# A change to a kernel

A Trainium2 kernel in Tile. Each change is traced through the code before it is run; then its result is given, and at the end why.

## The inputs

From the reference program:

~~~python
D_MODEL = 1024
BATCH = 1
SEQ = 1024
DEPTH = 1
N_HEADS = 8
N_KV_HEADS = 2
HEAD_DIM = 64
ATTN_WIDTH = N_HEADS * HEAD_DIM
KV_WIDTH = N_KV_HEADS * HEAD_DIM
WINDOW = 128
ATTN_BLOCK = 128
CONV_CH = 512
CONV_WIDTH = 31
Q_END = ATTN_WIDTH
K_END = Q_END + KV_WIDTH
V_END = K_END + KV_WIDTH
CONV_END = V_END + 2 * CONV_CH
IN_WIDTH = CONV_END + 2 * D_MODEL
N_EXPERTS = 32
TOP_K = 4
D_EXPERT = D_MODEL
SWIGLU_ALPHA = 1.702
SWIGLU_LIMIT = 7.0
MOE_BLOCK = 128
LN_EPS = 1e-5
DEEPNORM_ALPHA = (2 * DEPTH) ** 0.25
DEEPNORM_BETA = (8 * DEPTH) ** -0.25
kernel_name = "hybrid_swa_sink_conformer_moe_deepnorm"
_drawn_inputs = setup_inputs
def setup_inputs(seed: int = 0) -> dict:
    key = jax.random.key(seed)
    ks = jax.random.split(key, 24)
    def nrm(k, shape, scale):
        return jax.random.normal(k, shape, jnp.float32) * scale
    x = nrm(ks[0], (BATCH, SEQ, D_MODEL), 1.0)
    col_scale = jnp.ones((IN_WIDTH,), jnp.float32).at[K_END:V_END].set(DEEPNORM_BETA)
    w_in = nrm(ks[1], (DEPTH, D_MODEL, IN_WIDTH), D_MODEL ** -0.5) * col_scale
    b_in = nrm(ks[2], (DEPTH, IN_WIDTH), 0.02)
    attn_sinks = nrm(ks[3], (DEPTH, N_HEADS), 0.5)
    w_attn_br = nrm(ks[4], (DEPTH, ATTN_WIDTH, D_MODEL), ATTN_WIDTH ** -0.5 * DEEPNORM_BETA)
    conv_w = nrm(ks[5], (DEPTH, CONV_WIDTH, CONV_CH), CONV_WIDTH ** -0.5)
    conv_b = nrm(ks[6], (DEPTH, CONV_CH), 0.02)
    conv_ln_g = 1.0 + nrm(ks[7], (DEPTH, CONV_CH), 0.02)
    conv_ln_b = nrm(ks[8], (DEPTH, CONV_CH), 0.02)
    w_conv_br = nrm(ks[9], (DEPTH, CONV_CH, D_MODEL), CONV_CH ** -0.5 * DEEPNORM_BETA)
    b_conv_br = nrm(ks[10], (DEPTH, D_MODEL), 0.02)
    w_o = nrm(ks[11], (DEPTH, D_MODEL, D_MODEL), D_MODEL ** -0.5 * DEEPNORM_BETA)
    ln1_g = 1.0 + nrm(ks[12], (DEPTH, D_MODEL), 0.02)
    ln1_b = nrm(ks[13], (DEPTH, D_MODEL), 0.02)
    w_router = nrm(ks[14], (DEPTH, D_MODEL, N_EXPERTS), D_MODEL ** -0.5)
    b_router = nrm(ks[15], (DEPTH, N_EXPERTS), 0.01)
    w_up = nrm(ks[16], (DEPTH, N_EXPERTS, D_MODEL, 2 * D_EXPERT), D_MODEL ** -0.5)
    b_up = nrm(ks[17], (DEPTH, N_EXPERTS, 2 * D_EXPERT), 0.02)
    w_down = nrm(ks[18], (DEPTH, N_EXPERTS, D_EXPERT, D_MODEL), D_EXPERT ** -0.5 * DEEPNORM_BETA)
    b_down = nrm(ks[19], (DEPTH, N_EXPERTS, D_MODEL), 0.02)
    ln2_g = 1.0 + nrm(ks[20], (DEPTH, D_MODEL), 0.02)
    ln2_b = nrm(ks[21], (DEPTH, D_MODEL), 0.02)
    return {"x": x, "w_in": w_in, "b_in": b_in, "attn_sinks": attn_sinks, "w_attn_br": w_attn_br,
            "conv_w": conv_w, "conv_b": conv_b, "conv_ln_g": conv_ln_g, "conv_ln_b": conv_ln_b,
            "w_conv_br": w_conv_br, "b_conv_br": b_conv_br, "w_o": w_o, "ln1_g": ln1_g, "ln1_b": ln1_b,
            "w_router": w_router, "b_router": b_router, "w_up": w_up, "b_up": b_up,
            "w_down": w_down, "b_down": b_down, "ln2_g": ln2_g, "ln2_b": ln2_b}
def setup_inputs(seed=0):
    import zlib
    import numpy as np
    out = dict(_drawn_inputs(seed))
    spreads = {}
    factors = {'b_in': 5.049,
     'attn_sinks': 8.0,
     'conv_b': 5.464,
     'conv_ln_g': 7.29,
     'conv_ln_b': 8.0,
     'b_conv_br': 3.73,
     'b_router': 4.316,
     'b_up': 8.0,
     'b_down': 6.532,
     'ln2_g': 2.951,
     'ln2_b': 2.749}
    for name, (base, spread) in spreads.items():
        noise = np.random.default_rng([zlib.crc32(name.encode()), seed]).standard_normal(out[name].shape)
        drawn = base * np.exp(spread * noise) if base else spread * noise
        out[name] = jnp.asarray(drawn.astype(out[name].dtype))
    for name, factor in factors.items():
        out[name] = (out[name] * factor).astype(out[name].dtype)
    return out
~~~

## The kernel

This version passes the check below. Parts that the changes do not touch are left out, as marked.

~~~python
import math
from contextlib import ExitStack
import concourse.bass as bass
import concourse.tile as tile
from concourse import mybir
from concourse.masks import make_identity
from concourse._compat import with_exitstack
F32 = mybir.dt.float32
F32R = mybir.dt.float32r
BF16 = mybir.dt.bfloat16
I32 = mybir.dt.int32
U32 = mybir.dt.uint32
# ... lines 13 to 15 left out
PSUM = bass.MemoryType.PSUM
DRAM = bass.MemoryType.DRAM
P = 128
S = 1024
D = 1024
NB = 8
KC = 8
NE = 32
TOPK = 4
# ... lines 25 to 39 left out
NORD = 7
MID = 16
T_AT, RT, LOG, SEL = (18, 22), 2, 6, 9
TQ = 9
TA, TB, TC, TD, TE = 0, 2, 3, 7, 2
AHEAD = 6
BROW, BC, ACTB, XG = 2, 3, 3, 3
# ... lines 47 to 56 stand in the diff
                              ln1_b, w_router, b_router, w_up, b_up, w_down, b_down, ln2_g, ln2_b, out):
    nc = tc.nc
    x, w_in, b_in = x[0], w_in[0], b_in
    w_attn_br, w_conv_br, w_o = w_attn_br[0], w_conv_br[0], w_o[0]
    conv_w, w_router = conv_w[0], w_router[0]
    w_up, b_up, w_down, b_down = w_up[0], b_up[0], w_down[0], b_down[0]
    out = out[0]
    const = ctx.enter_context(tc.tile_pool(name="const", bufs=1))
    dram = ctx.enter_context(tc.tile_pool(name="dram", bufs=1, space=DRAM))
    ident = const.tile([P, P], F32, name="ident")
    make_identity(nc, ident)
    eps_t = const.tile([P, 1], F32, name="eps_t")
    nc.vector.memset(eps_t, EPS)
    hd = dram.tile([S + 3 * P, D], F32, name="hd")
    yd = dram.tile([S + 3 * P, D], F32, name="yd")
    bud = {w: dram.tile([NE, 2 * D], F32, name=f"bud{w}") for w in (P, 32)}
    xti = dram.tile([P, 2], I32, name="xti")
    tab = dram.tile([NE * TR, 2], F32, name="tab")
    def split(hi, lo, src):
        nc.scalar.activation(hi, src, AF.Copy)
        nc.vector.tensor_tensor(lo, src, hi.bitcast(F32), op=ALU.subtract)
# ... lines 78 to 81 left out
    def acc(name):
        return ps.tile([P, 512], F32, name=name, tag="acc", bufs=5)
    def trp(name):
        return ps.tile([P, 512], F32, name=name, tag="tr", bufs=3)
    class Expert:
        def __init__(self, pfx, cap, ev, idx, fast=True):
            self.pfx, self.cap, self.ev = pfx, cap, ev
            self.m, self.gi, self.si = idx
            full, rest = divmod(cap, P)
            self.full = full
            self.blocks = [(P, i * P) for i in range(full)]
            c = full * P
            for w in (64, 32):
                if rest & w:
# ... lines 96 to 101 stand in the diff
            self.xg, self.x = {}, {}
            self.act = {}
            self.aT = {}
            self.ys = {}
            self.brow = {}
        def t(self, tag, name, shape, dt=F32, bufs=2):
            return mo.tile(list(shape), dt, name=f"{self.pfx}{name}", tag=tag, bufs=bufs)
        def fetch(self, row=None):
            if row is None:
                row = self.ev(nc.gpsimd) * TR
            for i, (w, c) in enumerate(self.blocks):
                for g in range(P // w):
                    nc.gpsimd.dma_start(self.m[g * w:(g + 1) * w, i, :], tab[bass.ds(row + c, w), :])
        def indices(self):
            r = slice(0, self.nb)
            nc.vector.tensor_copy(self.gi[:, r], self.m[:, r, 0])
            for i, (w, c) in enumerate(self.blocks):
                if w < P:
                    nc.vector.tensor_scalar(self.si[:, i:i + 1], self.m[:, i, 0:1], float(P // w),
                                            (g32 if w == 32 else g64), op0=ALU.mult, op1=ALU.add)
        def gather(self, i):
            w = self.blocks[i][0]
            xg = self.xg[i] = self.t("xg", f"xg{i}", [P, D], bufs=XG)
            nc.gpsimd.indirect_dma_start(out=xg[:w, :], out_offset=None, in_=hd[:, :],
                                         in_offset=bass.IndirectOffsetOnAxis(ap=self.gi[:w, i:i + 1], axis=0))
        def x_T(self, i):
            w = self.blocks[i][0]
            if w == P and self.split:
                self.x[i] = tuple(self.t(f"x{a}{w}", f"x{a}{i}", [P, KC, w], F32R) for a in "hl")
# ... lines 131 to 133 left out
            for k0 in range(0, KC, n):
                t = trp(f"{self.pfx}xt{i}{k0}")
                for k in range(n):
                    nc.tensor.transpose(t[:, k * w:(k + 1) * w], self.xg[i][:w, (k0 + k) * P:(k0 + k + 1) * P],
                                        ident[:w, :w])
# ... lines 139 to 141 left out
                else:
                    nc.scalar.activation(self.x[i][0][:, k0:k0 + n, :], tv, AF.Copy)
        def load(self, s):
            ev = self.ev()
            self.raw[s], self.held[s] = [], []
            for h in range(2):
                raw = self.wslot(s, f"w{s}{h}")
                if s < 8:
                    v, k = s // 4, 2 * (s % 4) + h
                    src = w_up[bass.ds(ev, 1), k * P:(k + 1) * P, v * S:(v + 1) * S]
                else:
                    src = w_down[bass.ds(ev, 1), (s - 8) * 256:(s - 7) * 256, :].rearrange(
                        "e (p j) n -> p (e j) n", j=2)[:, h, :]
                nc.sync.dma_start(raw, src)
                self.raw[s].append(raw)
        def wslot(self, s, name, dt=F32):
            early = [j for j in wfree if (j in wraw) == (name[0] == "w")]
            i = early[0] if early else wfree[0]
            wfree.remove(i)
            wraw.discard(i)
            self.held[s].append(i)
            return mo.tile([P, D], dt, name=f"{self.pfx}{name}", tag=f"W{i}", bufs=1)
        def split_w(self, s, h):
            if self.split:
# ... lines 166 to 168 left out
                if not self.keep:
                    wraw.add(self.held[s][0])
                    wfree.append(self.held[s].pop(0))
                self.hi.setdefault(s, []).append(hi)
                self.lo.setdefault(s, []).append(lo)
        def load_row(self, u):
            if any(w == P for w, c in self.blocks):
                row = self.brow[u] = self.t("brow", f"br{u}", [1, 512], bufs=BROW)
                nc.gpsimd.dma_start(row, bud[P][bass.ds(self.ev(nc.gpsimd), 1), u * 512:(u + 1) * 512])
        def load_bias(self, v):
            for i, (w, c) in enumerate(self.blocks):
                if w < P:
                    ng = P // w
                    bg = self.bias[v, i] = self.t(f"bg{w}", f"bg{i}{v}", [P, 8 * w])
                    src = bud[P if w == 64 else 32][bass.ds(self.ev(nc.gpsimd), 1), v * S:(v + 1) * S].rearrange(
                        "e (g n) -> e g n", g=ng)
                    for g in range(ng):
                        nc.gpsimd.dma_start(bg[g * w:(g + 1) * w], src[:, g].to_broadcast([w, 8 * w]))
        def bias_of(self, u):
            if u in self.brow:
                bc = self.t("bc", f"bc{u}", [P, 512], bufs=BC)
                nc.gpsimd.partition_broadcast(bc, self.brow.pop(u))
                for i, (w, c) in enumerate(self.blocks):
                    if w == P:
                        self.bias[u // 2, i, u % 2] = bc
        def mm(self, s, before=None, between=None):
            if s < 8 and s % 4 == 0 or s == 8:
                self.acc = [[acc(f"{self.pfx}{'d' if s == 8 else 'u'}{s}{i}{h}") for h in range(2 if w == P else 1)]
                            for i, (w, c) in enumerate(self.blocks)]
            raw, hi, lo = self.raw.pop(s), self.hi.pop(s, None), self.lo.pop(s, None)
            order = list(range(self.nb))[::-1 if s % 2 else 1]
            for n, i in enumerate(order):
                w, c = self.blocks[i]
                if between and n and s % 2 == 0 and w < P and self.blocks[order[n - 1]][0] == P:
                    between()
                    between = None
                if before:
# ... lines 206 to 212 stand in the diff
                        terms = [(lhs[0], hi[kk]), (lhs[0], lo[kk]), (lhs[1], hi[kk])]
# ... lines 214 to 220 stand in the diff
                    else:
                        for j, (a, b) in enumerate(terms):
                            for g in range(ng):
                                if s < 8 and w == 32:
                                    rhs = b.rearrange("p (a f b t) -> p a b f t", a=2, b=2, t=2)[:, g // 2, g % 2]
                                else:
                                    rhs = b[:, g * 8 * w:(g + 1) * 8 * w]
                                nc.tensor.matmul(self.acc[i][0][g * w:(g + 1) * w, :8 * w], a[:, k, :], rhs,
                                                 start=st and j == 0, stop=sp and j == len(terms) - 1)
            wfree.extend(self.held.pop(s))
            return between
        def swiglu(self, v, i, h=0):
            w = self.blocks[i][0]
# ... lines 234 to 237 left out
            nc.vector.tensor_tensor(tt, self.acc[i][h][:, :n], self.bias[(v, i, h) if w == P else (v, i)], op=ALU.add)
            sg = self.t("sg", f"sg{v}{i}{h}", [P, n // 2])
            nc.scalar.activation(sg, tt[:, 0::2], AF.Sigmoid, scale=SWA)
# ... lines 241 to 245 left out
        def swiglus(self, v):
            for i, (w, c) in reversed(list(enumerate(self.blocks))):
                for h in range(2 if w == P else 1):
                    self.swiglu(v, i, h)
        def act_T(self, v, i):
            w = self.blocks[i][0]
            if v == 0:
                if w == P and self.split:
                    self.aT[i] = tuple(self.t(f"a{a}{w}", f"a{a}{i}", [P, KC, w], F32R) for a in "hl")
                else:
                    self.aT[i] = (self.t(f"ah{w}", f"ar{i}", [P, KC, w]),)
            t = trp(f"{self.pfx}aT{i}{v}")
            nq = w // 32
            k0 = 4 * v
            av = self.act[v, i].rearrange("p (g f j) -> p g j f", f=P, j=min(w // 32, 2))
            for q in range(nq):
                nc.tensor.transpose(t[:, q * P:(q + 1) * P], av[:, q // 2, q % 2, :] if w == P else av[:, 0, q, :],
                                    ident)
# ... lines 264 to 266 left out
            else:
                tv = t[:, :nq * P].rearrange("p (k t) -> p k t", t=w)
                dst = [a[:, k0:k0 + 4, :] for a in self.aT[i]]
            if len(dst) == 2:
                split(dst[0], dst[1], tv)
            else:
                nc.scalar.activation(dst[0], tv, AF.Copy)
# ... lines 274 to 280 stand in the diff
        def scatter(self):
            for i, (w, c) in enumerate(self.blocks):
                ix = self.gi[:, i:i + 1]
                if w < P or i:
                    ix = self.si[:, i:i + 1]
                if w == P and i:
                    nc.gpsimd.tensor_copy(ix, self.gi[:, i:i + 1])
                s = nc.gpsimd.indirect_dma_start(out=yd.rearrange("t (c d) -> (t c) d", c=P // w),
                                                 out_offset=bass.IndirectOffsetOnAxis(ap=ix, axis=0),
                                                 in_=self.ys.pop(i), in_offset=None, compute_op=ALU.add)
                if self.full > 1 and w == P:
                    tc.declare_no_dep(s.ins, group=f"add{self.pfx}", reason="a token has one slot of an expert")
                    tc.add_to_no_dep_group(f"add{self.pfx}", s.ins)
    with ExitStack() as dctx:
        dn = dctx.enter_context(tc.tile_pool(name="dn", bufs=1))
        wctx = ExitStack()
        wp = wctx.enter_context(tc.tile_pool(name="wp", bufs=2))
        ps = dctx.enter_context(tc.tile_pool(name="ps", bufs=1, space=PSUM))
        dctx.enter_context(tc.manual_schedule())
        def slot(tag, name, dt=F32, shape=(P, S)):
            return dn.tile(list(shape), dt, name=name, tag=tag)
        def mmps(name):
            return ps.tile([P, 512], F32, name=name, tag="mm", bufs=3)
        def tmp(name, shape=(P, S)):
            return wp.tile(list(shape), F32, name=name, tag="tmp", bufs=4)
# ... lines 306 to 330 left out
        def in_cols(*cols):
            n = P // len(cols)
            return [((slice(None), slice(None), slice(i * n, (i + 1) * n)),
                     w_in[:, c0:c0 + n].rearrange("(k p) n -> p k n", p=P)) for i, c0 in enumerate(cols)]
        U = []
        xin = []
        def load_x(b):
            t = slot(f"O{b}", f"xin{b}")
            nc.sync.dma_start(t, x[b * P:(b + 1) * P, :])
            xin.append(t)
        QM = dn.tile([P, KC, S], F32, name="qkv", tag="QM")
# ... lines 342 to 356 left out
        def post_q(c):
            def post(h, sl, t):
                nc.scalar.activation(Q[c][:, sl], t, AF.Identity, bias=bq[:, c:c + 1])
            return post
        def post_k(h, sl, t):
            nc.scalar.activation(KT[:, sl], t, AF.Identity, bias=bin_c(4))
        vf = []
        def post_v(h, sl, t):
            if h == 0:
                vf.append(tmp("v"))
            nc.scalar.activation(vf[0][:, sl], t, AF.Identity, bias=bin_c(5))
        A, SG = [], {}
        def post_ug(c):
            def post(h, sl, t):
                if h == 0:
                    SG[c] = tmp(f"sg{c}")
                nc.scalar.activation(SG[c][:, sl], t, AF.Sigmoid, bias=bin_c(10 + c))
# ... lines 374 to 379 left out
        GT, M, GB = {}, [], {}
        def post_ga(c):
            def post(h, sl, t):
                if h == 0:
                    GT[c] = tmp(f"gt{c}")
                nc.scalar.activation(GT[c][:, sl], t, AF.Sigmoid, bias=bin_c(14 + c))
            return post
        def post_ya(c):
            def post(h, sl, t):
                if not M:
                    M.append(dn.tile([P, KC, S], F32, name="merged", tag="QM"))
                nc.vector.tensor_tensor(M[0][:, c, sl], t, GT[c][:, sl], op=ALU.mult)
            return post
        def post_gb(c):
            def post(h, sl, t):
                if h == 0:
                    GB[c] = slot(f"O{c}", f"gb{c}")
                nc.scalar.activation(GB[c][:, sl], t, AF.Sigmoid, bias=bin_c(22 + c))
# ... lines 398 to 406 left out
        U.append(Unit("uk", in_cols(Q_END), KC, X, post_k))
        U.append(Unit("uvv", in_cols(K_END), KC, X, post_v))
        for c in range(4):
            U.append(Unit(f"ug{c}", in_cols(V_END + 512 + c * P), KC, X, post_ug(c)))
            U.append(Unit(f"uv{c}", in_cols(V_END + c * P), KC, X, post_uv(c)))
            if c == 0:
                for q in range(4):
                    U.append(Unit(f"uq{q}", in_cols(q * 64, (q + 4) * 64), KC, X, post_q(q)))
# ... lines 415 to 420 left out
        for c in range(KC):
            U.append(Unit(f"gb{c}", in_cols(C_END + D + c * P), KC, X, post_gb(c)))
        for c in range(KC):
            U.append(Unit(f"yb{c}", [(slice(None), w_conv_br[:, cols(c)].rearrange("(c p) n -> p c n", p=P))], 4,
                          lambda: (ZH, ZL), post_yb(c)))
        def ahead(i):
            if i + 2 < len(U):
                U[i + 2].load()
            if i + 1 < len(U):
                U[i + 1].split()
        def run_unit(i, mid=None, hooks={}):
            ahead(i)
# ... lines 433 to 453 left out
        for c in range(4):
            a = slot(f"A{c}", f"a{c}", shape=(P, PAD + S))
            nc.gpsimd.memset(a[:, :PAD], 0.0)
            A.append(a)
# ... lines 458 to 465 left out
        for t in (hd, yd):
            for i in range(3):
                nc.gpsimd.dma_start(t[S + i * P:S + (i + 1) * P, :], zt)
# ... lines 469 to 471 left out
        nc.gpsimd.iota(it[:, :, 0], pattern=[[1, tq]], base=S, channel_multiplier=0,
# ... lines 473 to 476 left out
        nc.vector.tensor_copy(swap[:, 0:64], ident[:, 64:128])
        nc.vector.tensor_copy(swap[:, 64:128], ident[:, 0:64])
        def columns():
            t = ps.tile([P, 512], F32, name="pcol_ps", tag="o", bufs=1)
            nc.tensor.transpose(t[:, :50], prow, ident[:50, :50])
# ... lines 482 to 549 left out
        def scores(b, cs=(0, 2)):
            k0, W = keys(b)
# ... lines 552 to 569 left out
        def softmax(b):
            k0, W = keys(b)
# ... lines 572 to 579 left out
            for j in range(8):
                nc.scalar.activation(sc[j][:, :W], sc[j][:, :W], AF.Exp, bias=nm[:, j:j + 1],
                                     accum_out=dsum[:, j:j + 1])
            DS[b] = es, dsum
        def normalise(b):
            k0, W = keys(b)
# ... lines 586 to 741 left out
        M = M[0]
        wctx.close()
        wp = dctx.enter_context(tc.tile_pool(name="wp2", bufs=2, reuse_waits="tile"))
        rt = ctx.enter_context(tc.tile_pool(name="rt", bufs=1, side="right", reuse_waits="tile"))
        LG = []
        for i, ap in enumerate((ln1_g, ln1_b)):
            row = slot(f"C{i}", f"lrow{i}", shape=(1, D))
            nc.sync.dma_start(row, ap)
            bc = slot(f"A{i}", f"lbc{i}")
# ... lines 751 to 763 left out
        before = rt.tile([P, P], BF16, name="before")
        nc.gpsimd.memset(before, 1.0)
        nc.gpsimd.affine_select(before, before, pattern=[[1, P]], compare_op=ALU.is_gt, fill=0.0, base=0,
# ... lines 767 to 769 left out
        IDX = (rt.tile([P, NE, 4, 2], F32, name="slt"), rt.tile([P, NE, 4], I32, name="gi"),
               rt.tile([P, NE, 4], I32, name="si"))
# ... lines 772 to 776 left out
        for c in sorted(set(CAPS)):
            i, n = CAPS.index(c), CAPS.count(c)
            nc.gpsimd.memset(capr[:, i:i + n], float(c))
        id4 = wp.tile([P, NE], F32, name="id4", tag="id4", bufs=1)
        nc.gpsimd.tensor_copy(id4, ident[:, 0:NE])
        for g in range(1, P // NE):
            nc.gpsimd.tensor_tensor(id4, id4, ident[:, g * NE:(g + 1) * NE], op=ALU.add)
        ida = wp.tile([P, P], F32, name="ida", tag="ida", bufs=1)
        nc.gpsimd.tensor_scalar(ida, ident, ALPHA, None, op0=ALU.mult)
# ... lines 786 to 797 left out
        MS, ST, RG, WO, YB, DST = {}, {}, {}, {}, {}, {}
        def wo_split(b):
            MS[b] = tuple(wp.tile([P, KC, P], F32R, name=f"m{a}{b}", tag=f"w{a}") for a in "hl")
            split(MS[b][0], MS[b][1], M[:, :, b * P:(b + 1) * P])
        def wo_mm(b, h, mid={}):
# ... lines 803 to 805 left out
            for ml, W in ((MS[b][0], WH), (MS[b][0], WL), (MS[b][1], WH)):
                for k in range(KC):
                    nc.tensor.matmul(t, ml[:, k, :], W[k][:, sl], start=n == 0, stop=n == 3 * KC - 1)
# ... lines 809 to 811 left out
            if h == 0:
                ST[b] = wp.tile([P, 2, 6], F32, name=f"st{b}", tag="st")
            WO[b, h] = t
        def wo_post(b, h):
            sl = halves[h]
            nc.vector.scalar_tensor_tensor(HB[b][:, sl], HB[b][:, sl], ALPHA, WO[b, h], op0=ALU.mult, op1=ALU.add)
            nc.vector.bn_stats(ST[b][:, h, :], HB[b][:, sl])
        def ln1(b, mid=None):
            hb = HB[b]
            mv = wp.tile([P, 2], F32, name=f"mv{b}", tag="mv")
            nc.vector.bn_aggr(mv, ST[b])
            rstd = wp.tile([P, 1], F32, name=f"rstd{b}", tag="rstd")
            nc.scalar.activation(rstd, mv[:, 1:2], AF.Sqrt, bias=eps_t)
            if mid:
                mid()
            nc.vector.reciprocal(rstd, rstd)
            for sl in halves:
                nc.vector.scalar_tensor_tensor(hb[:, sl], hb[:, sl], mv[:, 0:1], LG[0][:, sl], op0=ALU.subtract, op1=ALU.mult)
# ... lines 830 to 834 left out
        def route_T(b, is_=range(2)):
# ... lines 836 to 838 left out
            for i in is_:
                t = ps.tile([P, 512], F32, name=f"hTp{b}{i}", tag="s", bufs=2)
                for k in range(4):
                    nc.tensor.transpose(t[:, k * P:(k + 1) * P], HB[b][:, (4 * i + k) * P:(4 * i + k + 1) * P], ident)
                nc.scalar.activation(hT[:, 4 * i:4 * i + 4, :], t.rearrange("p (k t) -> p k t", k=4), AF.Copy)
        def route(b):
            hT = HT.pop(b)
# ... lines 846 to 852 left out
        def select(b):
            t, part = LGP.pop(b)
# ... lines 855 to 858 left out
            ng, ex, es = sm(b, "ng", [1]), sm(b, "ex", [TOPK]), sm(b, "esum", [1])
            nc.vector.max(top, lgt)
            nc.vector.tensor_scalar(ng, top[:, 0:1], -1.0, None, op0=ALU.mult)
            nc.scalar.activation(ex, top[:, :TOPK], AF.Exp, bias=ng, accum_out=es)
# ... lines 863 to 865 left out
            nc.vector.tensor_tensor(e4, iota0[:, None, :].to_broadcast([P, TOPK, NE]),
                                    tif[:, :, None].to_broadcast([P, TOPK, NE]), op=ALU.is_equal)
            nc.vector.tensor_reduce(mk, e4.rearrange("p k e -> p e k"), axis=AX.X, op=ALU.add)
# ... lines 869 to 873 left out
            RG[b] = (e4, ex, es, tif)
        def rank(b):
            e4, ex, es, tif = RG[b]
            t = mmps(f"rkp{b}")
            nc.tensor.matmul(t[:, :NE], before, MSK[:, b, :], start=True, stop=b == 0)
            if b:
                nc.tensor.matmul(t[:, :NE], onesb, CM[:, b, :], start=False, stop=True)
            nc.vector.reciprocal(es, es)
            nc.vector.tensor_scalar(REC[:, b, :, 1], ex, es, None, op0=ALU.mult)
            e4r, rk, dst = sm(b, "e4r", [TOPK, NE]), sm(b, "rk", [TOPK]), sm(b, "dst", [TOPK], I32)
            nc.vector.tensor_tensor(e4r, e4, t[:, None, :NE].to_broadcast([P, TOPK, NE]), op=ALU.mult)
            nc.vector.tensor_reduce(rk, e4r, axis=AX.X, op=ALU.add)
            nc.vector.scalar_tensor_tensor(dst, tif, float(TR), rk, op0=ALU.mult, op1=ALU.add)
            RG[b], DST[b] = e4, dst
        def place(b):
            for k in range(TOPK):
                nc.gpsimd.tensor_scalar(REC[:, b, k, 0:1], prt, float(b * P), None, op0=ALU.add)
                i = nc.gpsimd.indirect_dma_start(out=tab[:, :], out_offset=bass.IndirectOffsetOnAxis(
                    ap=DST[b][:, k:k + 1], axis=0), in_=REC[:, b, k, :], in_offset=None)
                tc.declare_no_dep(i.ins, group="place", reason="every token has a slot of its own")
                tc.add_to_no_dep_group("place", i.ins)
        def weigh(b):
            e4 = RG[b]
            e4g, rg = sm(b, "e4g", [TOPK, NE]), sm(b, "rg", [3, NE], F32R)
            nc.vector.tensor_tensor(e4g, e4, REC[:, b, :, 1][:, :, None].to_broadcast([P, TOPK, NE]), op=ALU.mult)
            gt = sm(b, "gt", [NE])
            nc.vector.tensor_reduce(gt, e4g.rearrange("p k e -> p e k"), axis=AX.X, op=ALU.add)
            eng = nc.gpsimd if b < NB - 2 else nc.vector
            eng.tensor_copy(rg[:, 0:2, :], gt[:, None, :].to_broadcast([P, 2, NE]))
            eng.tensor_tensor(rg[:, 2, :], gt, rg[:, 0, :].bitcast(F32), op=ALU.subtract)
            RG[b] = rg
        def ranks_T(b):
            n = 3 * NE
            t = ps.tile([P, 512], F32, name=f"rgp{b}", tag="o", bufs=1)
            nc.tensor.transpose(t[:n, :P], RG[b].rearrange("p g e -> p (g e)").bitcast(F32), ident)
            nc.scalar.activation(RGT[:n, b, :], t[:n, :P], AF.Copy)
# ... lines 910 to 912 left out
        def y_init(b):
            yi = slot("O3" if b == NB - 1 else f"O{4 + b % 2}", f"yi{b}")
            for h, sl in enumerate(halves):
                nc.vector.scalar_tensor_tensor(yi[:, sl], HB[b][:, sl], ALPHA, YB[b, h], op0=ALU.mult, op1=ALU.add)
            (nc.sync if b < NB - 3 else nc.scalar).dma_start(yd[b * P:(b + 1) * P, :], yi)
        def y_ps(b, tag):
            for h, sl in enumerate(halves):
# ... lines 920 to 922 left out
        def y_out(b):
            yi = slot(f"O{4 + b % 2}", f"yi{b}")
            for h, sl in enumerate(halves):
                nc.scalar.activation(yi[:, sl], YB[b, h], AF.Copy)
            nc.scalar.dma_start(yd[b * P:(b + 1) * P, :], yi)
        small = lambda n, sh, dt=F32: rt.tile(list(sh), dt, name=n, tag=n)
# ... lines 929 to 934 left out
        def order():
# ... lines 936 to 941 left out
            nc.vector.tensor_reduce(erank, cmp, axis=AX.X, op=ALU.add)
# ... lines 943 to 947 left out
        nc.gpsimd.tensor_copy(bcol[:, 1, :], prt[:NE].to_broadcast([NE, P]))
        gated = [0]
        def expert_of(j):
            ev = {}
            def value(eng=None):
                key = gated[0], eng
                if key not in ev:
                    src = (ids, ids2)[gated[0]]
# ... lines 956 to 962 stand in the diff
            last = b == NB - 1
            if 1 <= b < NB - 2:
                wo_load(b + 2)
            wo_mm(b, 0, dict(zip(T_AT, (lambda: route_T(b - 1, (0,)), lambda: route_T(b - 1, (1,))))) if b else {})
            wo_post(b, 0)
            if b == 1:
                nc.scalar.activation(bd[:3 * NE], bdr[:3 * NE], AF.Copy)
                nc.gpsimd.tensor_tensor(bd[NE:2 * NE], bdr[NE:2 * NE], bd[NE:2 * NE].bitcast(F32), op=ALU.subtract)
            if not last:
                wo_split(b + 1)
            sel = {RT: lambda: ranks_T(b - 2) if b > 1 else None, LOG: lambda: route(b - 1), SEL: lambda: select(b - 1)} if b else {}
            if not last:
# ... lines 975 to 999 left out
        nc.scalar.activation(ids, t[0:1, 64:64 + NE], AF.Copy)
# ... lines 1001 to 1014 left out
        for e in ex[:2]:
            e.fetch()
            e.indices()
        t = ps.tile([P, 512], F32, name="ccol_ps", tag="o", bufs=1)
        ccol = small("ccol", [NE, 1])
        nc.tensor.matmul(t[:NE, 0:1], CM[:, NB, :], onesb[:, 0:1], start=True, stop=True)
        nc.vector.tensor_copy(ccol, t[:NE, 0:1])
    mctx = ExitStack()
    mo = mctx.enter_context(tc.tile_pool(name="mo", bufs=2, reuse_waits="tile"))
    ps = ctx.enter_context(tc.tile_pool(name="mps", bufs=2, space=PSUM, reuse_waits="tile"))
# ... lines 1025 to 1039 stand in the diff
                while t >= 0 and q < min(2 * t + AHEAD, 2 * total):
                    if q // 2 >= nl:
                        return free >= 2
                    e = G[q // 2][0]
                    if e.split:
                        free -= 2
                        if free < 0:
                            return False
                        free += not e.keep
                    q += 1
                if t >= 0:
                    e = G[t][0]
                    free += (6 if e.keep else 4) if e.split else 2
            return True
        def split_ahead(g, n=AHEAD):
            nonlocal nsplit
            while nsplit < min(2 * g + n, 2 * total):
                t = nsplit // 2
                G[t][0].split_w(G[t][1], nsplit % 2)
                nsplit += 1
        def load_ahead(g):
            nonlocal nloaded
            while nloaded < total and fits(g):
                G[nloaded][0].load(G[nloaded][1])
                nloaded += 1
        def overflow():
            t = trp("scnt_ps")
# ... lines 1067 to 1069 left out
            nc.vector.tensor_tensor(over, t[:, 0:NE], capr, op=ALU.subtract)
# ... lines 1071 to 1073 left out
            for m in range(1, S // P):
# ... lines 1075 to 1083 left out
            nc.vector.tensor_reduce(xcol[:, 1:2], cum2, axis=AX.X, op=ALU.add)
            nc.vector.tensor_tensor(cum, cum, nx, op=ALU.subtract)
# ... lines 1086 to 1088 left out
            nc.vector.tensor_reduce(xcol[:, 0:1], idr, axis=AX.X, op=ALU.add)
            nc.vector.tensor_tensor(cum, cum, nx, op=ALU.mult)
            nc.vector.tensor_reduce(xcol[:, 2:3], cum, axis=AX.X, op=ALU.add)
            nc.vector.scalar_tensor_tensor(xcol[:, 2:3], prt, float(P), xcol[:, 2:3], op0=ALU.mult, op1=ALU.add)
            nc.vector.scalar_tensor_tensor(xcol[:, 1:2], xcol[:, 0:1], float(TR), xcol[:, 2:3], op0=ALU.mult, op1=ALU.add)
            nc.vector.tensor_scalar(xcol[:, 1:2], xcol[:, 1:2], float(NE * TR - P), None, op0=ALU.min)
            xci = small("xci", [P, 2], I32)
# ... lines 1096 to 1126 stand in the diff
            if dve:
                st = mo.tile([P, 2, 6], F32, name=f"fst{b}", tag="fst")
                for h, sl in enumerate(HALVES):
                    nc.vector.bn_stats(st[:, h, :], y[:, sl])
                mv = mo.tile([P, 2], F32, name=f"fmv{b}", tag="fmv")
                nc.vector.bn_aggr(mv, st)
# ... lines 1133 to 1145 stand in the diff
            nc.scalar.activation(s[:, 3], s[:, 2], AF.Sqrt, bias=eps_t, scale=1.0 / D)
            nc.vector.reciprocal(s[:, 3], s[:, 3])
            for b in bs:
                y = FY.pop(b)
                nc.vector.scalar_tensor_tensor(y, y, F["s"][:, 3, b:b + 1], F["w", 1], op0=ALU.mult, op1=ALU.add)
                nc.sync.dma_start(out[b * P:(b + 1) * P, :], y)
        def fin_blocks(*bs):
            for b in bs:
                if b >= 0:
# ... lines 1155 to 1223 stand in the diff
            if not todo[g]:
                del todo[g]
            for f, a in fs:
                if of(f.__name__):
                    f(*a)
        for g in range(FIRST):
            G[g][0].load(G[g][1])
            nloaded += 1
        for e, i in blocks[:XG]:
            e.gather(i)
# ... lines 1234 to 1237 left out
        e = ex[0]
        e.x_T(0)
        split_ahead(-1)
        for g in sorted(g for g in todo if g < 0):
            behind(g)
        nc.vector.tensor_copy(bcol[:, 0, :], ccol[0:NE].to_broadcast([NE, P]))
        for g, (e, s) in enumerate(G):
            split_ahead(g)
            between = e.mm(s, (lambda i: e.x_T(i) if i else None) if g == 0 else None,
                           lambda: behind(g, lambda name: name in ("x_T", "act_T")))
            if between:
                between()
            if g == 200:
                overflow()
# ... lines 1252 to 1260 stand in the diff
        with tc.For_i(0, nxv, 1) as it:
            xe = mo.tile([1, 2], I32, name="xe", tag="xe")
            nc.sync.dma_start(xe, xti[bass.ds(it, 1), :])
            ev = {n: n.value_load(xe[0:1, 0:1], min_val=0, max_val=NE - 1) for n in (nc.sync, nc.gpsimd)}
            row = nc.gpsimd.value_load(xe[0:1, 1:2], min_val=0, max_val=NE * TR - P)
            idx = [mo.tile([P, 4, 2], F32, name="xm", tag="xm"), mo.tile([P, 4], I32, name="xgi", tag="xgi"), None]
            e = Expert("x", P, lambda eng=nc.sync: ev[eng], idx, fast=False)
            e.fetch(row)
            e.indices()
            e.gather(0)
            e.x_T(0)
            for s in range(12):
                e.load(s)
                e.mm(s)
                if s in (3, 7):
# ... lines 1276 to 1279 left out
                    e.act_T(s // 4, 0)
            e.scale_out(0)
            e.scatter()
        for b in range(NB):
            fin_load(b, f"W{b}", "ry")
# ... lines 1285 to 1287 left out
_INS = ['x', 'w_in', 'b_in', 'attn_sinks', 'w_attn_br', 'conv_w', 'conv_b', 'conv_ln_g', 'conv_ln_b', 'w_conv_br',
        'b_conv_br', 'w_o', 'ln1_g', 'ln1_b', 'w_router', 'b_router', 'w_up', 'b_up', 'w_down', 'b_down', 'ln2_g',
        'ln2_b']
_OUTS = [((1, S, D), 'float32')]
def kernel(**inputs):
# ... lines 1293 to 1299 left out
    for name in _INS:
        a = _np.ascontiguousarray(inputs[name])
        arrays[f"in_{name}_dram"] = a
        args.append(nc.dram_tensor(f"in_{name}_dram", a.shape, _mybir.dt.from_np(a.dtype), kind="ExternalInput").ap())
    for i, (shape, dtype) in enumerate(_OUTS):
        dt = _mybir.dt.from_np(_np.dtype(dtype))
        args.append(nc.dram_tensor(f"out_{i}_dram", shape, dt, kind="ExternalOutput").ap())
# ... lines 1307 to 1310 left out
~~~

## The check

Each version is built for the chip and then run in the instruction-level simulator with its race detector on. The run must end, and the outputs must be finite and agree with the reference within bounds. A version can fail by a data race, a semaphore race, a deadlock, NaN or inf, wrong values, a read of memory that it has not written, or a refusal by the build. The simulator fills memory that was never written with NaN and refuses most reads of bytes that still belong to an earlier tile. Tile gives a tile its slot at its first write; tiles of one tag take their slots in the order in which the code first writes them, while other ready work may be reordered; a deadlock over slots is found when the kernel is built.

## Change 1, to the kernel above

~~~diff
--- before.py
+++ after.py
@@ -47,10 +47,13 @@
 V_AT, S_AT = (2, 3, 4, 5, 7), (0, 3)
 CAPS = [320, 288, 256, 256, 256, 256, 192, 192, 192, 160, 160, 160, 160, 128, 128, 128,
         128, 128, 128, 96, 96, 96, 96, 96, 64, 64, 64, 64, 64, 64, 64, 64]
-PAIRS = [(6, 31), (1, 30), (13, 19), (2, 29), (9, 14), (3, 28), (10, 15), (0, 27), (21, 22), (4, 26), (8, 20), (16, 23),
-         (11, 17), (7, 24), (12, 18), (5, 25)]
+LANES = [([6, 7, 8, 9, 10, 11, 12], [13, 14, 15, 16, 17, 18, 31]),
+         ([0, 2, 1, 3, 4], [24, 19, 25, 20, 26, 21, 27, 22, 28, 23, 29, 30])]
+LAST = 5
+UNITS = {128: 12, 64: 8, 32: 5}
 TR = 9 * P
-FDVE = (0, 2, 5)
+FDVE = ()
+RING = 4
 @with_exitstack
 def kernel_body(ctx: ExitStack, tc: tile.TileContext, x, w_in, b_in, attn_sinks, w_attn_br,
                               conv_w, conv_b, conv_ln_g, conv_ln_b, w_conv_br, b_conv_br, w_o, ln1_g,
@@ -96,6 +99,7 @@
                     self.blocks.append((w, c))
                     c += w
             self.nb = len(self.blocks)
+            self.tail = False
             self.split = fast and full > 0
             self.keep = any(w < P for w, c in self.blocks)
             self.raw, self.held, self.hi, self.lo, self.bias = {}, {}, {}, {}, {}
@@ -206,7 +210,10 @@
                     before(i)
                 lhs = self.x[i] if s < 8 else self.aT[i]
                 ng = P // w
-                for kk in range(2):
+                by = [(kk, range(2)) for kk in range(2)]
+                if s == 11 and self.tail:
+                    by = [(kk, (h,)) for h in range(2) for kk in range(2)]
+                for kk, hs in by:
                     k = 2 * (s % 4) + kk if s < 8 else 2 * (s - 8) + kk
                     st, sp = k == 0, k == KC - 1
                     if w == P and self.split:
@@ -214,7 +221,7 @@
                     else:
                         terms = [(lhs[0], raw[kk])]
                     if w == P:
-                        for h in range(2):
+                        for h in hs:
                             for j, (a, b) in enumerate(terms):
                                 nc.tensor.matmul(self.acc[i][h], a[:, k, :], b[:, h * 512:(h + 1) * 512],
                                                  start=st and j == 0, stop=sp and j == len(terms) - 1)
@@ -274,7 +281,7 @@
         def scale_out(self, i):
             w = self.blocks[i][0]
             n = D * w // P
-            ys = self.ys[i] = self.t(f"ys{w}", f"ys{i}", [P, n])
+            ys = self.ys[i] = self.t("xl128" if self.tail else f"ys{w}", f"ys{i}", [P, n])
             for h, a in enumerate(self.acc[i]):
                 m = min(n, 512)
                 nc.scalar.activation(ys[:, h * m:(h + 1) * m], a[:, :m], AF.Copy, scale=self.m[:, i, 1:2])
@@ -956,7 +963,25 @@
                     ev[key] = (eng or nc.sync).value_load(src[0:1, j:j + 1], min_val=0, max_val=NE - 1)
                 return ev[key]
             return Expert(f"p{j}", CAPS[j], value, [t[:, j] for t in IDX])
-        ex = [expert_of(j) for pair in PAIRS for j in pair]
+        seq = []
+        for heavy, light in LANES:
+            hs, ls = ([(j, ph) for j in lane for ph in range(3)] for lane in (heavy, light))
+            work = lambda j: sum(UNITS[w] for w in (P,) * (CAPS[j] // P) + tuple(w for w in (64, 32) if CAPS[j] & w))
+            tot, done, n = sum(work(j) for j, ph in hs), 0, 0
+            for m, (j, ph) in enumerate(hs):
+                seq.append((j, ph))
+                done += work(j)
+                run = []
+                while n < len(ls) and not (ls[n][1] == 2 and (ls[n][0], 1) in run) and (not run or (
+                        len(ls) - n >= len(hs) - m and 2 * (n + 1) * tot <= 2 * len(ls) * done + 3 * tot)):
+                    run.append(ls[n])
+                    n += 1
+                seq += run
+            assert n == len(ls)
+        seq += [(LAST, ph) for ph in range(3)]
+        xj = {j: expert_of(j) for j, ph in seq}
+        ex = list(xj.values())
+        ex[-1].tail = True
         wo_load(2)
         wo_split(0)
         for b in range(NB):
@@ -1025,15 +1050,16 @@
     wfree, wraw = list(range(NSL)), set()
     with tc.manual_schedule():
         NS = 12
-        pairs = [(ex[n], ex[n + 1]) for n in range(0, NE, 2)]
-        G = [(e, 4 * ph + s) for pair in pairs[:-1] for ph in range(3) for e in pair for s in range(4)]
-        G += [(e, s) for e in pairs[-1] for s in range(NS)]
+        G = [(xj[j], 4 * ph + s) for j, ph in seq for s in range(4)]
         total = len(G)
         pos = {(e.pfx, s): g for g, (e, s) in enumerate(G)}
         nloaded = 0
+        kept = []
         nsplit = 0
         def fits(g):
             free, q, nl = len(wfree) - 2, nsplit, nloaded + 1
+            if g >= pos[last.pfx, 0] - 8:
+                free -= RING + 1 - len(kept)
             if free < 0:
                 return False
             for t in range(g + 1, total):
@@ -1096,31 +1122,25 @@
             nc.vector.tensor_copy(xci, xcol[:, 0:2])
             nc.sync.dma_start(xti[:, :], xci)
         last = ex[-1]
-        assert [w for w, c in last.blocks] == [64]
+        assert [w for w, c in last.blocks] == [P, P]
         FY, F = {}, {}
         HALVES = (slice(0, 512), slice(512, 1024))
-        in_halves = lambda ap: ap.rearrange("t (c d) -> (t c) d", c=2)
         def fin_const():
             for i, ap in enumerate((ln2_g, ln2_b)):
                 t = F["w", i] = mo.tile([P, D], F32, name=f"l2w{i}", tag="xg", bufs=XG)
                 nc.gpsimd.dma_start(t, ap.to_broadcast([P, D]))
-            for i, ap in enumerate((ln2_g, ln2_b)):
-                t = F["h", i] = mo.tile([P, 512], F32, name=f"l2h{i}", tag="bc", bufs=BC)
-                for h, sl in enumerate(HALVES):
-                    nc.gpsimd.dma_start(t[h * 64:(h + 1) * 64], ap[:, sl].to_broadcast([64, 512]))
-            av, df = (mo.tile([P, P], F32, name=n, tag=n, bufs=1) for n in ("f_av", "f_df"))
-            for h in range(2):
-                nc.vector.tensor_tensor(av[:, h * 64:(h + 1) * 64], ident[:, 0:64], ident[:, 64:128], op=ALU.add)
-            nc.vector.tensor_scalar(av, av, 0.5, None, op0=ALU.mult)
-            nc.vector.tensor_tensor(df, ident, av, op=ALU.subtract)
-            F["av"], F["df"] = av, df
             F["s"] = mo.tile([P, 4, NB], F32, name="f_s", tag="f_s", bufs=1)
+            while len(kept) < RING + 1:
+                kept.append(wfree.pop())
         def fin_gather():
-            F["y"] = mo.tile([P, 512], F32, name="yg", tag="ys64", bufs=2)
-            nc.gpsimd.indirect_dma_start(out=F["y"], out_offset=None, in_=in_halves(yd),
-                                         in_offset=bass.IndirectOffsetOnAxis(ap=last.si[:, 0:1], axis=0))
-        def fin_load(b, tag, pfx="fy"):
-            FY[b] = mo.tile([P, D], F32, name=f"{pfx}{b}", tag=tag, bufs=1 if tag[0] == "W" else 2)
+            for i in range(2):
+                F["y", i] = mo.tile([P, D], F32, name=f"yg{i}", tag="xh128", bufs=2)
+                nc.gpsimd.indirect_dma_start(out=F["y", i], out_offset=None, in_=yd[:, :],
+                                             in_offset=bass.IndirectOffsetOnAxis(ap=last.gi[:, i:i + 1], axis=0))
+        def fin_load(b, tag=None, pfx="fy"):
+            if tag is None:
+                tag = f"W{kept[b % RING]}"
+            FY[b] = mo.tile([P, D], F32, name=f"{pfx}{b}", tag=tag, bufs=1)
             nc.gpsimd.dma_start(FY[b], yd[b * P:(b + 1) * P, :])
         def fin_stats(b, dve=False):
             y, s = FY[b], F["s"][:, :, b:b + 1]
@@ -1133,13 +1153,10 @@
                 nc.vector.tensor_scalar(s[:, 1], mv[:, 0:1], -1.0, None, op0=ALU.mult)
                 nc.vector.tensor_scalar(s[:, 2], mv[:, 1:2], float(D), None, op0=ALU.mult)
             else:
-                for i, f in enumerate((AF.Copy, AF.Square)):
-                    o = mo.tile([P, D], F32, name=f"fo{b}{i}", tag="ys128")
-                    if i == 0:
-                        nc.scalar.activation(o, y, AF.Copy, accum_out=s[:, 0])
-                        nc.scalar.activation(s[:, 1], s[:, 0], AF.Copy, scale=-1.0 / D)
-                    else:
-                        nc.scalar.activation(o, y, AF.Square, bias=s[:, 1], accum_out=s[:, 2])
+                o = mo.tile([P, D], F32, name=f"fo{b}", tag=f"W{kept[RING]}", bufs=1)
+                nc.scalar.activation(o, y, AF.Copy, accum_out=s[:, 0])
+                nc.scalar.activation(s[:, 1], s[:, 0], AF.Copy, scale=-1.0 / D)
+                nc.scalar.activation(o, y, AF.Square, bias=s[:, 1], accum_out=s[:, 2])
             nc.vector.scalar_tensor_tensor(y, y, s[:, 1], F["w", 0], op0=ALU.add, op1=ALU.mult)
         def fin_out(*bs):
             s = F["s"][:, :, bs[0]:bs[-1] + 1]
@@ -1155,69 +1172,86 @@
                     fin_stats(b, b in FDVE)
                 else:
                     fin_out(~b)
-        def fin_slots():
-            y = F["y"]
-            nc.vector.scalar_tensor_tensor(y, last.acc[0][0], last.m[:, 0, 1:2], y, op0=ALU.mult, op1=ALU.add)
-            st = mo.tile([P, 6], F32, name="fsts", tag="fst")
-            nc.vector.bn_stats(st, y)
-            mv = mo.tile([P, 2], F32, name="fmvs", tag="fmv")
+        def fin_slots(i):
+            y = F["y", i]
+            st = mo.tile([P, 2, 6], F32, name=f"fsts{i}", tag="fst")
+            for h, sl in enumerate(HALVES):
+                nc.vector.scalar_tensor_tensor(y[:, sl], last.acc[i][h], last.m[:, i, 1:2], y[:, sl], op0=ALU.mult, op1=ALU.add)
+                nc.vector.bn_stats(st[:, h, :], y[:, sl])
+            mv = mo.tile([P, 2], F32, name=f"fmvs{i}", tag="fmv")
             nc.vector.bn_aggr(mv, st)
-            t = trp("fsp")
-            nc.tensor.matmul(t[:, 0:2], F["av"], mv, start=True, stop=True)
-            nc.tensor.matmul(t[:, 2:3], F["df"], mv[:, 0:1], start=True, stop=True)
-            s = mo.tile([P, 4], F32, name="fss", tag="fss", bufs=1)
-            nc.vector.tensor_copy(s[:, 0:3], t[:, 0:3])
-            nc.vector.scalar_tensor_tensor(s[:, 3:4], s[:, 2:3], s[:, 2:3], s[:, 1:2], op0=ALU.mult, op1=ALU.add)
-            nc.scalar.activation(s[:, 3:4], s[:, 3:4], AF.Sqrt, bias=eps_t)
-            nc.vector.scalar_tensor_tensor(y, y, s[:, 0:1], F["h", 0], op0=ALU.subtract, op1=ALU.mult)
-            nc.vector.reciprocal(s[:, 3:4], s[:, 3:4])
-            nc.vector.scalar_tensor_tensor(y, y, s[:, 3:4], F["h", 1], op0=ALU.mult, op1=ALU.add)
-        def fin_scatter():
-            nc.gpsimd.indirect_dma_start(out=in_halves(out), out_offset=bass.IndirectOffsetOnAxis(
-                ap=last.si[:, 0:1], axis=0), in_=F["y"], in_offset=None, bounds_check=2 * S - 1, oob_is_err=False)
+            s = mo.tile([P, 1], F32, name=f"fss{i}", tag="fss", bufs=2)
+            nc.scalar.activation(s, mv[:, 1:2], AF.Sqrt, bias=eps_t)
+            nc.vector.scalar_tensor_tensor(y, y, mv[:, 0:1], F["w", 0], op0=ALU.subtract, op1=ALU.mult)
+            nc.vector.reciprocal(s, s)
+            nc.vector.scalar_tensor_tensor(y, y, s, F["w", 1], op0=ALU.mult, op1=ALU.add)
+            nc.gpsimd.indirect_dma_start(out=out[:, :], out_offset=bass.IndirectOffsetOnAxis(
+                ap=last.gi[:, i:i + 1], axis=0), in_=y, in_offset=None, bounds_check=S - 1, oob_is_err=False)
         todo = {}
         rank_of = ("x_T", "swiglus", "act_T", "scale_out", "bias_of", "scatter", "fetch", "indices", "gather", "load_row",
                    "load_bias", "fin_const", "fin_gather", "fin_load", "fin_blocks")
         def at(g, f, *a):
             todo.setdefault(g, []).append((f, a))
-        blocks = [(e, i) for e in ex for i in range(e.nb)]
-        g0 = {e.pfx: pos[e.pfx, 0] for e in ex}
-        tpos = [g0[e.pfx] - (5 if n % 2 == 0 and n else 2) - e.nb + i for n, e in enumerate(ex) for i in range(e.nb)]
+        p0 = [pos[e.pfx, 0] for e in ex]
+        upto = [0]
+        for e, s in G:
+            upto.append(upto[-1] + sum(UNITS[w] for w, c in e.blocks))
+        def ahead(g, units):
+            return max((h for h in range(g) if upto[h + 1] <= upto[g] - units), default=-1)
+        heavy_of = {j for hs, ls in LANES for j in hs} | {LAST}
+        heavy = {xj[j].pfx for j in heavy_of}
+        def heavy_before(g):
+            return next(h for h in range(g - 4, -1, -4) if G[h][0].pfx in heavy)
+        tpos, before = {}, None
         for n, e in enumerate(ex):
-            p = g0[e.pfx] // 24 * 24
+            for i in range(e.nb):
+                if e.pfx in heavy:
+                    tpos[e.pfx, i] = pos[before.pfx, 11] - e.nb + i if before else i - e.nb
+                else:
+                    tpos[e.pfx, i] = heavy_before(p0[n]) + 2 - e.nb + i
+            if e.pfx in heavy:
+                before = e
+        blocks = sorted(((e, i) for e in ex for i in range(e.nb)), key=lambda ei: tpos[ei[0].pfx, ei[1]])
+        for n, e in enumerate(ex):
+            p = tpos[e.pfx, 0]
             if n > 1:
-                at(p - 21, e.fetch)
-                at(p - 17, e.indices)
+                at(max(3, ahead(p, 300)), e.fetch)
+                at(max(7, ahead(p, 230)), e.indices)
             for v in range(2):
                 q = pos[e.pfx, 4 * v]
-                at(min(q, g0[e.pfx] + 1) - 4 if e is last else q - 4, e.load_bias, v)
+                at(q - 4, e.load_bias, v)
                 at(q - 4, e.load_row, 2 * v)
                 at(q - 3, e.load_row, 2 * v + 1)
                 at(q, e.bias_of, 2 * v)
                 at(q + 1, e.bias_of, 2 * v + 1)
                 at(q + 3, e.swiglus, v)
+            q1, q2 = pos[e.pfx, 4], pos[e.pfx, 8]
             for i in range(e.nb):
-                d = -2 if n % 2 and e is not last and e.full == 0 else 0
-                at(pos[e.pfx, 4] + (d or (1 if e.nb > 1 else 0)), e.act_T, 0, i)
-                at(pos[e.pfx, 8] + (d or 0), e.act_T, 1, i)
+                if e.pfx in heavy or e.full:
+                    at(q1 + (1 if e.nb > 1 else 0), e.act_T, 0, i)
+                    at(q2 + (1 if e is last else 0), e.act_T, 1, i)
+                else:
+                    at(q1 + 2 if G[q1 - 1][0] is e else q1 - 2, e.act_T, 0, i)
+                    at(q2 - 2, e.act_T, 1, i)
                 if e is not last:
                     at(pos[e.pfx, 11], e.scale_out, i)
             if e is not last:
-                at(pos[e.pfx, 11] + (0 if e is ex[-2] else 2), e.scatter)
+                at(min(pos[e.pfx, 11] + 2, pos[last.pfx, 0] - 1), e.scatter)
         q = pos[last.pfx, 0]
-        at(q - 3, fin_const)
+        at(q - 1, fin_const)
         for b in range(NB):
-            at(q, fin_load, b, ("xh128", "xl128", "ah128", "al128")[b // 2])
-        at(q + 1, fin_gather)
-        for s, what in ((7, (0, 2)), (8, (1, ~0, ~2)), (9, (3, ~1, 5)), (10, (~3, 4, ~5, ~4)), (11, (6, 7, ~6, ~7))):
+            at(q + (0 if b < RING else 6 + b // 2), fin_load, b)
+        at(q + 8, fin_gather)
+        for s, what in ((4, (0,)), (5, (~0, 1)), (6, (~1, 2)), (8, (~2, 3)), (9, (~3, 4, 5)), (10, (~4, ~5, 6, 7)),
+                        (11, (~6, ~7))):
             at(q + s, fin_blocks, *what)
         for n, (e, i) in enumerate(blocks):
             if n >= XG:
-                f = g0[e.pfx] // 24 * 24
-                at(max(tpos[n - XG], f - 16), e.gather, i)
-        for n, (e, i) in enumerate(blocks):
+                d, o = blocks[n - XG]
+                at(max(tpos[d.pfx, o], ahead(tpos[e.pfx, i], 220), 8 if e not in ex[:2] else -9), e.gather, i)
+        for e, i in blocks:
             if e is not ex[0]:
-                at(tpos[n], e.x_T, i)
+                at(tpos[e.pfx, i], e.x_T, i)
         def behind(g, of=lambda f: True):
             fs = sorted(todo.pop(g, ()), key=lambda fa: rank_of.index(fa[0].__name__))
             todo[g] = [fa for fa in fs if not of(fa[0].__name__)]
@@ -1252,9 +1286,10 @@
             load_ahead(g)
             behind(g)
         assert not todo
-        fin_slots()
-        fin_scatter()
-        last.scale_out(0)
+        for i in (1, 0):
+            fin_slots(i)
+        for i in range(2):
+            last.scale_out(i)
     nxv = nc.values_load(nxi[0:1, 0:1], min_val=0, max_val=NPX)
     with tc.If(nxv > 0):
         last.scatter()
~~~

### Trace

1. The diff, hunk by hunk.
- Constants: `PAIRS` becomes `LANES`, `LAST = 5`, `UNITS`; `FDVE` is empty, `RING = 4`.
- `Expert`: a `tail` flag. In `mm`, step 11 of the tail runs `h` outside `kk`. `scale_out` of the tail uses tag `xl128`.
- `seq`, `xj`, `ex`: a new order of expert phases; `G` has four steps per entry.
- `fits` holds back `RING + 1` W slots near the end; `kept` takes five of them in `fin_const`.
- `fin_*`: the last expert now has two 128-row blocks. `yg` is in `xh128`, the `fy` ring is in `W{kept[..]}`, `fo` is in `W{kept[4]}`, and `fin_slots` scatters rows to `out`.
- The `at(...)` calls: new positions for fetch, indices, gather, x_T, act_T and scatter.

2. Does `seq` hold every expert once, with its assertion true? The lanes hold 6–18, 31, then 0–4 and 19–30, then 5: all 32. In lane 1, 21 heavy entries meet 21 light ones; after the first append `20 >= 21` is false, so they alternate. In lane 2, 15 heavy entries (tot 399) meet 36 light ones. By hand, `n` after each heavy entry is 2, 5, 8, 11, 14, 16, 17, 20, 23, 26, 28, 29, 32, 35, 36. At m = 13 the bound is 35.33 and `36 - 34 >= 2`, so n reaches 35, and m = 14 adds phase 2 of expert 30 alone. `assert n == len(ls)` holds. Phase 2 never follows its own phase 1 in one run. Total is 384.

3. Are the names that get rebound harmful? `ahead` is redefined, but `run_unit` used the old one earlier. `before` becomes an Expert; `rank` read the tile earlier in the block loop. The body of `overflow` is partly left out; its printed lines do not use `before`. `fits` reads `last`, which is set before the first `load_ahead` in the loop. No printed line reads a stale name.

4. Gather order. The first blocks sorted by `tpos` are expert 6 (-2, -1) and 13 (1); the three upfront gathers belong to `ex[:2]`, fetched and indexed before. For a later block, fetch is at `max(3, ahead(p,300))`, indices at `max(7, ahead(p,230))`, gather at no less than `ahead(tpos,220)` and 8. At equal `g`, `rank_of` puts x_T, then fetch, indices, gather. A block's gather lies before its own x_T unless four blocks shared one `tpos`; one expert's blocks have consecutive positions, and only a heavy and a light expert can meet. So `gi` and `xg` are written before they are read.

5. Two buffers for `xh128` and `xl128`? In lane 1 a heavy and a light P block are live together; heavy 7 writes at 17, after expert 6's phase 1 (8–11) and 13's (12–15). Expert 0 needs two slots, near the end of expert 12, when both are free. In lane 2 the lights have no P block. The 64-wide and 32-wide ones are one heavy plus one light at a time. This fits.

6. `aT` and bias. A light's `act_T(0)` with consecutive phases is at `q1 + 2`, after its swiglu at `q1 - 1`; otherwise it is at `q1 - 2`, at least three steps after. `act_T(1)` at `q2 - 2` follows `q1 + 3`, since `q2 >= q1 + 8`. Heavy `act_T(1)` at `q2` comes before step 10, the first to read k = 4. The tail's at `q2 + 1` is also before step 10. `bg64` at a light's first phase: the heavy's was read at q-1, so v0 and v1 are the two live. Rows: `bias_of` ranks ahead of `load_row`. The allocations printed here fit.

7. PSUM for the tail: four `acc` banks per phase of five, each drained by swiglus at step 3 before step 4 writes. Reordered step 11 keeps `start` false and sets `stop` at k = 7 for each bank, so each sum still gets all its terms. The Trainium skill's PSUM page states that the first matmul of a group clears bits over a bank; each half has its own bank, so loop order over `h` disturbs nothing.

8. Can `wfree.pop()` run dry in `fin_const` at q-1? From q-8, `fits` subtracts five at every simulated step, splits included. Loads accepted by q-9 lie behind about 22 slots of experts 4 and 30 that drain by q-1. The last mm of 30 extends `wfree` before `behind(q - 1)`. NSL is left out, but the reserve covers printed behaviour.

9. Tail data. Scatter of expert 4 is at q-3, of 30 at `min(q+1, q-1)`, after its scale_out by rank. So every add to `yd` is emitted before `fin_load` at q and `fin_gather` at q+8. `yg` takes `xh128` after step 7, its last reader. Padding rows have index S or more; `bounds_check=S - 1` drops them on `out`, and `yd` has rows up to S + 3P. `ln2` tiles replace `xg` slots whose readers were emitted by q-6. Operands: VectorE reads one PSUM input each, and GpSimd none.

10. The `fy` ring. Blocks 4, 5 load at q+8 after `~0` (q+5) and `~1` (q+6). Block 6 at q+9 follows `~2` at q+8. Block 7 is at `6 + 7//2` = q+9, and `~3` is at q+9 too; `rank_of` puts `fin_load` before `fin_blocks`. So the write of `fy7` is emitted ahead of the last readers of `fy3`. Is it a cycle? The load waits on the GpSimd queue. `fin_out(3)` uses ScalarE, VectorE and SyncE, and its inputs were loaded earlier: `fy3` at q, `l2w` at q-1. `fin_stats(4)` and `(5)` read loads of q+8. Nothing there waits on GpSimd work behind the load, so other ready work can go on and free the slot. It would be a cycle if emission order bound across engines.

11. `fo` uses `W{kept[4]}`, while the rerun's `fin_load(b, f"W{b}", "ry")` uses W0 to W7. A match with a live `ry` would make `fo` wait for a tile it reads. The lines that call stats there are left out; the `dve` branch, now unused in the main path, would avoid it. No finding.

12. Weighing. Values, indices and PSUM groups agree. The riskiest new access is `fy7` into `fy3`'s slot at q+9, closed by `fin_out(3)` needing nothing behind that load; step 11 remains open through left-out lines. The forecast is a pass, with a slot deadlock as the likeliest way to fail.

Verdict before the run: it passes the check (chance of passing: 62 in 100).

### Result

The version passed the check. It also gave the right result on a Trainium2 chip.

## Why change 1 passed

A near version deadlocked:

~~~text
DeadlockException: Deadlock detected!
Tile xys0_18637 (needed by I-18414, BassTileLoopBlock from kernel.py::1296) is waiting for a slot of tag 'ys128' of pool 'mo' (bufs=2); all of that tag's slots are held by p5ys0_18385, p5ys1_18388.
If the tiles on a line above must be live at the same time, raise bufs= for their tag or give some of them another tag.
  line 1342, in kernel: with _tile.TileContext(nc) as tc:
~~~

From that version to this one:

~~~diff
--- before.py
+++ after.py
@@ -282,5 +282,5 @@
             w = self.blocks[i][0]
             n = D * w // P
-            ys = self.ys[i] = self.t(f"ys{w}", f"ys{i}", [P, n])
+            ys = self.ys[i] = self.t("xl128" if self.tail else f"ys{w}", f"ys{i}", [P, n])
             for h, a in enumerate(self.acc[i]):
                 m = min(n, 512)
@@ -1249,5 +1249,5 @@
             if n >= XG:
                 d, o = blocks[n - XG]
-                at(max(tpos[d.pfx, o], ahead(tpos[e.pfx, i], 220)), e.gather, i)
+                at(max(tpos[d.pfx, o], ahead(tpos[e.pfx, i], 220), 8 if e not in ex[:2] else -9), e.gather, i)
         for e, i in blocks:
             if e is not ex[0]:
~~~

The riskiest place is the end. `last.scale_out(i)` now makes two [P, D] tiles, whose only printed reader is `last.scatter()` inside `with tc.If(nxv > 0)`. The rerun expert `x` has one 128-row block, so its `e.scale_out(0)` in the `For_i` also asks for `ys128`.

The near version named the tail's tiles `ys128` too. Its message shows the result: `xys0_18637`, needed by a `BassTileLoopBlock`, waits while `p5ys0_18385` and `p5ys1_18388` hold both slots (bufs=2). The rule comes from the message; that the release cannot come before the block because the reader sits under the `If` is likely, not printed.

Here `"xl128" if self.tail` moves the pair to a two-slot tag whose x tiles are last read at the tail's step 7. The rerun expert has `fast=False`, so `self.split` is false and the printed `xh128`/`xl128` pair is not made for it. Before the change, the last expert was 64 wide and used `ys64`.

The second differing line guards expert 7. Without the 8, its gathers fall at 1 and 2, yet its `fetch` is at 3 and `indices` at 7: `gi` would be read unwritten (not run).

The trace in hindsight. No step decided the tag: step 1 lists `xl128` for the tail, but no step asks who else takes `ys128`, so the deadlock the near version met was not examined. Step 4 did close the gather with its floor of 8.

Step 9 is false in "every add to `yd` is emitted before `fin_load`": the tail's `last.scatter()` and the rerun's `e.scatter()` add later under the `If`, before the `ry` reloads. The claim holds for the other 31 experts.

Step 8's "about 22 slots" is a loose count: by the printed `fits`, expert 4 gives back 4 slots a step and expert 30 gives back 2, which is 24 over their last four steps each, and NSL is left out. Its five also come off once per `fits` call, before the loop, not at every simulated step, though the reserve then lasts through the loop. Step 11 rested on left-out lines. The result settles that `wfree` does not run dry, that step 10's `fy7` wait is no cycle, and that step 11's tags build without deadlock. Step 2's counts recompute correctly. Step 6 is too broad in "A light's `act_T(0)`": the 128-wide lights 13 to 18 take the branch `if e.pfx in heavy or e.full`, so theirs are at `q1` and `q2`, still after their swiglus.

To carry over. When a reordering makes a different expert the last one, check which tag its outputs take if their only reader is inside a later conditional block, and whether a loop there needs slots of that tag.
